# A change to a kernel

A Trainium2 kernel in Tile for eight cores. Each change is traced through the code before it is run; then its result is given, and at the end why.

## The inputs

From the reference program:

~~~python
D_MODEL = 1024
BATCH = 1
SEQ = 2048
DEPTH = 1
D_RNN = D_MODEL
RNN_BLOCKS = 16
RNN_BLOCK = D_RNN // RNN_BLOCKS
CONV_WIDTH = 4
LRU_C = 8.0
N_HEADS = 8
HEAD_DIM = D_MODEL // (2 * N_HEADS)
V_DIM = 2 * HEAD_DIM
D_QK = N_HEADS * 2 * HEAD_DIM
D_ATTN = N_HEADS * V_DIM
Q_BLOCK = 128
SPLIT_SIZES = (D_RNN, D_RNN, D_QK, D_QK, D_ATTN, D_ATTN, 2 * D_MODEL)
D_IN_TOTAL = sum(SPLIT_SIZES)
NORM_EPS = 1e-6
kernel_name = "hawk_diffattn_gated_parallel_block"
_first_inputs = setup_float32
_narrow_inputs = setup_float32
~~~

The reference program's inputs, by name, type and shape, before any split over the cores:

~~~text
x: bfloat16 [1, 2048, 1024]
pre_g: bfloat16 [1, 1024]
post_g: bfloat16 [1, 1024]
w_in: bfloat16 [1, 1024, 8192]
conv_w: bfloat16 [1, 4, 1024]
conv_b: bfloat16 [1, 1024]
lru_wa: bfloat16 [1, 16, 64, 64]
lru_ba: bfloat16 [1, 16, 64]
lru_wx: bfloat16 [1, 16, 64, 64]
lru_bx: bfloat16 [1, 16, 64]
lru_a: bfloat16 [1, 1024]
attn_lq1: bfloat16 [1, 64]
attn_lk1: bfloat16 [1, 64]
attn_lq2: bfloat16 [1, 64]
attn_lk2: bfloat16 [1, 64]
subln_g: bfloat16 [1, 128]
w_br_rnn: bfloat16 [1, 1024, 1024]
w_br_attn: bfloat16 [1, 1024, 1024]
w_out: bfloat16 [1, 1024, 1024]
~~~

## The kernel

This version passes the check below.

~~~python
import concourse.bass as bass
import concourse.tile as tile
from concourse import mybir
from concourse.kernels.custom_comms.mesh import (
    tile_mesh_allgather_device,
    tile_mesh_alltoall_device,
)
ALL = ("core_a", "core_b", "hbm")
F32 = mybir.dt.float32
BF = mybir.dt.bfloat16
ACT = mybir.ActivationFunctionType
ALU = mybir.AluOpType
AX = mybir.AxisListType
GROUPS = [list(range(8))]
EPS = 1e-6
LAM_INIT = 0.2
BOUND = 64.0
THR = (BOUND * 8.0) ** 2
def input_shard_spec():
    return {
        "conv_w": (None, None, ALL),
        "conv_b": (None, ALL),
        "lru_wa": (None, ALL, None, None),
        "lru_wx": (None, ALL, None, None),
        "lru_ba": (None, ALL, None),
        "lru_bx": (None, ALL, None),
        "lru_a": (None, ALL),
    }
def kernel(tc, ins, outs):
    nc = tc.nc
    out = outs[0]
    pid = nc.sync.partition_id()
    V, S, G, T = nc.vector, nc.scalar, nc.gpsimd, nc.tensor
    from contextlib import ExitStack
    with ExitStack() as st:
        cst = st.enter_context(tc.tile_pool(name="cst", bufs=1))
        big = st.enter_context(tc.tile_pool(name="big", bufs=1))
        ov = st.enter_context(tc.tile_pool(name="ov", bufs=1))
        wk = st.enter_context(tc.tile_pool(name="wk", bufs=2))
        sm = st.enter_context(tc.tile_pool(name="sm", bufs=4))
        pp = st.enter_context(tc.tile_pool(name="pp", bufs=2, space=bass.MemoryType.PSUM))
        ps_s = st.enter_context(tc.tile_pool(name="pss", bufs=2, space=bass.MemoryType.PSUM))
        ps_o = st.enter_context(tc.tile_pool(name="pso", bufs=2, space=bass.MemoryType.PSUM))
        ET = mybir.EngineType
        man = ExitStack()
        man.enter_context(tc.manual_schedule(engines={ET.PE, ET.SP, ET.Pool}))
        ug = [[ov.tile([128, 8, 4, 128], BF, name=f"ug{p}{h}", offset=p * 16384 + h * 8192) for h in range(2)] for p in range(2)]
        wgm = ov.tile([128, 8, 2048], BF, name="wgm", offset=32768)
        wA = ov.tile([128, 8, 6, 128], BF, name="wA", offset=81920)
        xo = big.tile([128, 2, 1024], BF, name="xo")
        for p in range(2):
            nc.sync.dma_start(out=xo[:, p, :], in_=ins["x"][0, bass.ds(pid * 128 + p * 1024, 128), :])
        wv = ins["w_in"].rearrange("o (t p) f -> p (o t) f", p=128)
        def load_wA(part):
            return nc.sync.dma_start(out=wA[:, :, part, :], in_=wv[:, :, bass.ds(pid * 128 + part * 1024, 128)])
        def load_wgm(c):
            return nc.sync.dma_start(out=wgm[:, :, c * 512:(c + 1) * 512], in_=wv[:, :, 6144 + c * 512:6144 + (c + 1) * 512])
        load_wA(2)
        load_wA(3)
        load_wgm(0)
        prm = cst.tile([32, 128], BF, name="prm")
        V.memset(prm[:], 0.0)
        S.dma_start(out=prm[0:8, :], in_=ins["pre_g"][0].rearrange("(t p) -> t p", p=128))
        S.dma_start(out=prm[8:12, :], in_=ins["conv_w"][0])
        S.dma_start(out=prm[12:13, :], in_=ins["conv_b"][:, :])
        S.dma_start(out=prm[13:14, :], in_=ins["lru_ba"][0].rearrange("g j -> (g j)").unsqueeze(0))
        G.dma_start(out=prm[14:15, :], in_=ins["lru_bx"][0].rearrange("g j -> (g j)").unsqueeze(0))
        G.dma_start(out=prm[15:16, :], in_=ins["lru_a"][:, :])
        G.dma_start(out=prm[16:17, :], in_=ins["subln_g"][:, :])
        ident = cst.tile([128, 128], BF, name="ident")
        G.memset(ident[:], 1.0)
        G.affine_select(out=ident[:], in_=ident[:], pattern=[[-1, 128]], compare_op=ALU.is_equal, fill=0.0, base=0, channel_multiplier=1)
        mhalf = cst.tile([128, 8], F32, name="mhalf")
        G.memset(mhalf[:], -0.5)
        def rsqrt(dst, src, n):
            G.tensor_tensor(dst, src, mhalf[:, 0:n], ALU.pow)
        qz = big.tile([128, 2, 2048], BF, name="qz")
        kz = big.tile([128, 2, 2048], BF, name="kz")
        lo, hi = slice(0, 64), slice(64, 128)
        V.memset(kz[hi, 0, :], 0.0)
        V.memset(kz[lo, 1, :], 0.0)
        uo = big.tile([128, 2, 8, 128], BF, name="uo")
        prmf = cst.tile([128, 32], F32, name="prmf")
        uns = []
        for p in range(2):
            sq = wk.tile([128, 1024], BF, tag="sq", name="sq", bufs=1)
            ss = sm.tile([128, 1], F32, tag="ss", name="ss")
            S.activation(sq[:], xo[:, p, :], ACT.Square, accum_out=ss[:])
            ms = sm.tile([128, 1], F32, tag="ms", name="ms")
            V.tensor_scalar(ms[:], ss[:], 1.0 / 1024, EPS, ALU.mult, ALU.add)
            rs = sm.tile([128, 1], F32, tag="rs", name="rs")
            rsqrt(rs[:], ms[:], 1)
            un = wk.tile([128, 1024], BF, tag="un", name="un")
            V.tensor_scalar(un[:], xo[:, p, :], rs[:], None, ALU.mult)
            uns.append(un)
        late = []
        with tc.collective(replica_groups=GROUPS, shared_outs=[ug[p][h][:] for p in range(2) for h in range(2)], sems=4, stream="u") as cc:
            incs = []
            for p in range(2):
                for h in range(2):
                    pt = ps_s.tile([128, 4, 128], BF, tag="s", name="pt")
                    for t in range(4):
                        T.transpose(pt[:, t, :], uns[p][:, (h * 4 + t) * 128:(h * 4 + t + 1) * 128], ident[:])
                    if p == 0 and h == 0:
                        ppr = pp.tile([128, 32], BF, tag="p", name="ppr")
                        T.transpose(ppr[:], prm[:], ident[0:32, 0:32])
                        V.tensor_copy(prmf[:], ppr[:])
                    V.tensor_tensor(uo[:, p, h * 4:h * 4 + 4, :], pt[:], prmf[:, h * 4:h * 4 + 4].unsqueeze(2).to_broadcast([128, 4, 128]), ALU.mult)
                    k = p * 2 + h
                    incs.append(cc.remote_dma_broadcast_einops(
                        ug[p][h][:].rearrange("p r t k -> p r (t k)"), uo[:, p, h * 4:h * 4 + 4, :].rearrange("p t k -> p (t k)"),
                        remote_sem=cc.sems[k], repeat="R p f -> S p R f"))
            trig = cc.last_trigger.ins.name
            for k in range(4):
                cc.wait_inc(cc.sems[k], incs[k], acquire=[ug[k // 2][k % 2][:]])
        for f, arg in ((load_wA, 0), (load_wA, 4), (load_wA, 5), (load_wA, 1), (load_wgm, 1), (load_wgm, 2), (load_wgm, 3)):
            ld = f(arg)
            if not late:
                tc.add_manual_dep(ld.ins, trig, mybir.DependencyInfo(mybir.DependencyClass.Sync, mybir.DependencyReason.DATA), reason="loads after the sends")
            late.append(ld)
        wg = cst.tile([128, 2, 128], BF, name="wg")
        V.memset(wg[:], 0.0)
        for i, n in enumerate(("lru_wa", "lru_wx")):
            for g in range(2):
                nc.sync.dma_start(out=wg[g * 64:(g + 1) * 64, i, g * 64:(g + 1) * 64], in_=ins[n][0, g])
        lam_in = cst.tile([128, 4, 64], BF, name="lam_in")
        for i, n in enumerate(("attn_lq1", "attn_lk1", "attn_lq2", "attn_lk2")):
            nc.sync.dma_start(out=lam_in[:, i, :], in_=ins[n][0, :].partition_broadcast(128))
        post_b = cst.tile([128, 1024], BF, name="post_b")
        nc.sync.dma_start(out=post_b[:], in_=ins["post_g"][0, :].partition_broadcast(128))
        G.memset(qz[hi, 0, :], 0.0)
        G.memset(qz[lo, 1, :], 0.0)
        for r in (64, 96):
            V.memset(kz[r:r + 1, 0, :], 1.0)
            V.memset(kz[r - 64:r - 63, 1, :], 1.0)
        bones = cst.tile([128, 128], BF, name="bones")
        G.memset(bones[:], 0.0)
        G.memset(bones[0:64, 0:64], 1.0)
        G.memset(bones[64:128, 64:128], 1.0)
        onec = cst.tile([128, 1], BF, name="onec")
        G.memset(onec[:], 1.0)
        xr = big.tile([128, 3 + 2048], BF, name="xr")
        G.memset(xr[:, 0:3], 0.0)
        va = big.tile([128, 16, 129], BF, name="va")
        G.memset(va[:, :, 128:129], 1.0)
        hb = cst.tile([128, 2], F32, name="hb")
        V.tensor_scalar(hb[:], prmf[:, 13:15], 0.5, None, ALU.mult)
        cwf = prmf[:, 8:12]
        ab = cst.tile([128, 4], F32, name="ab")
        S.activation(ab[:, 0:1], prmf[:, 15:16], ACT.Abs)
        S.activation(ab[:, 0:1], ab[:, 0:1], ACT.Exp, scale=-1.0)
        S.activation(ab[:, 0:1], ab[:, 0:1], ACT.Ln, bias=1.0)
        V.tensor_scalar(ab[:, 1:2], prmf[:, 15:16], -1.0, 0.0, ALU.mult, ALU.max)
        V.tensor_tensor(ab[:, 2:3], ab[:, 0:1], ab[:, 1:2], ALU.add)
        sp4 = cst.tile([128, 2], F32, name="sp4")
        V.tensor_scalar(sp4[:, 0:1], ab[:, 2:3], 4.0, None, ALU.mult)
        V.tensor_scalar(sp4[:, 1:2], ab[:, 2:3], -4.0, None, ALU.mult)
        subf = cst.tile([128, 1], F32, name="subf")
        V.tensor_scalar(subf[:], prmf[:, 16:17], (1.0 - LAM_INIT) * 0.5, None, ALU.mult)
        gt = big.tile([128, 2, 8, 256], BF, name="gt")
        def gm_unit(u):
            ps = pp.tile([128, 2, 256], F32, tag="p", name="ps")
            for j in range(2):
                col = (u * 2 + j) * 128
                for t in range(8):
                    T.matmul(ps[:, j, :], wgm[:, t, col:col + 128], uo[:, :, t, :], start=t == 0, stop=t == 7)
                if j == 0:
                    yield
            tg = wk.tile([128, 2, 256], BF, tag="tg", name="tg", bufs=1)
            S.activation(tg[:], ps[:], ACT.Tanh, scale=0.5)
            d = (u % 4) * 2
            V.tensor_scalar(gt[:, u // 4, d:d + 2, :], tg[:], 0.5, 0.5, ALU.mult, ALU.add)
            yield
        for u in range(2):
            for _ in gm_unit(u):
                pass
        def mm(ps, part, c, ts):
            for t in ts:
                T.matmul(ps, wA[:, t, part, :], ug[c // 2][t // 4][:, (c % 2) * 4:(c % 2) * 4 + 4, t % 4, :], start=t == 0, stop=t == 7)
        nmx = cst.tile([128, 2, 4], F32, name="nmx")
        def qk_mm(tiles, p, h):
            for cc_ in range(2):
                for n in range(2):
                    mm(tiles[cc_][:, n, :], 2 + n, p * 2 + cc_, range(h * 4, h * 4 + 4))
        def qk_evac(tiles, p):
            res = []
            for cc_ in range(2):
                c = p * 2 + cc_
                tk = slice(c * 512, (c + 1) * 512)
                for n, z in ((0, qz), (1, kz)):
                    ps = tiles[cc_][:, n, :]
                    V.tensor_copy(z[lo, 0, tk], ps[lo, :])
                    if n == 0:
                        V.tensor_copy(z[hi, 1, tk], ps[hi, :])
                    else:
                        S.copy(z[hi, 1, tk], ps[hi, :])
                    sqn = wk.tile([128, 512], BF, tag="sqn", name="sqn", bufs=4)
                    S.activation(sqn[:], ps, ACT.Square)
                    res.append((n, c, sqn))
            return res
        def qk_norm(res):
            for n, c, sqn in res:
                pn = ps_o.tile([128, 512], F32, tag="o", name="pn")
                T.matmul(pn[:], bones[:], sqn[:], start=True, stop=True)
                V.reduce_max(nmx[:, n, c:c + 1], pn[:], axis=AX.X)
        t0 = [ps_s.tile([128, 2, 512], F32, tag="s", name="pqk") for _ in range(2)]
        qk_mm(t0, 0, 0)
        qk_mm(t0, 0, 1)
        r0 = qk_evac(t0, 0)
        t1 = [ps_s.tile([128, 2, 512], F32, tag="s", name="pqk") for _ in range(2)]
        qk_mm(t1, 1, 0)
        qk_norm(r0)
        qk_mm(t1, 1, 1)
        r1 = qk_evac(t1, 1)
        sza = big.tile([128, 16, 128], BF, name="sza")
        def vza(u):
            ps = pp.tile([128, 2, 256], F32, tag="p", name="ps")
            for j in range(2):
                ti = u * 2 + j
                for t in range(8):
                    T.matmul(ps[:, j, :], ug[ti // 8][t // 4][:, ti % 8, t % 4, :], wA[:, t, 4:6, :], start=t == 0, stop=t == 7)
            ti = u * 2
            V.tensor_copy(va[:, ti:ti + 2, 0:128], ps[:, :, 0:128])
            tz = wk.tile([128, 2, 128], F32, tag="tz", name="tz")
            S.activation(tz[:], ps[:, :, 128:256], ACT.Tanh, scale=0.5)
            V.scalar_tensor_tensor(sza[:, ti:ti + 2, :], tz[:], 1.0, ps[:, :, 128:256], ALU.add, ALU.mult)
        yrs = big.tile([128, 8, 2, 128], BF, name="yrs")
        a = ov.tile([128, 2048], F32, name="a", offset=65536)
        m2 = ov.tile([128, 2048], F32, name="m2", offset=73728)
        bb = ov.tile([128, 2048], F32, name="bb", offset=94208)
        def xr_proj(c):
            ps = pp.tile([128, 512], F32, tag="p", name="ps")
            mm(ps[:], 0, c, range(8))
            V.tensor_copy(xr[:, 3 + c * 512:3 + (c + 1) * 512], ps[:])
            xc = wk.tile([128, 512], F32, tag="xc", name="xc", bufs=1)
            V.tensor_scalar(xc[:], xr[:, c * 512:c * 512 + 512], cwf[:, 0:1], prmf[:, 12:13], ALU.mult, ALU.add)
            for k in range(1, 3):
                V.scalar_tensor_tensor(xc[:], xr[:, c * 512 + k:c * 512 + k + 512], cwf[:, k:k + 1], xc[:], ALU.mult, ALU.add)
            xb = wk.tile([128, 512], BF, tag="xb", name="xb")
            V.scalar_tensor_tensor(xb[:], xr[:, c * 512 + 3:c * 512 + 515], cwf[:, 3:4], xc[:], ALU.mult, ALU.add)
            return xb
        def lru_in(c, xb):
            tk = slice(c * 512, (c + 1) * 512)
            pr = pp.tile([128, 512], F32, tag="p", name="pr")
            T.matmul(pr[:], wg[:, 0, :], xb[:], start=True, stop=True)
            tr = wk.tile([128, 512], F32, tag="tr", name="tr")
            S.activation(tr[:], pr[:], ACT.Tanh, bias=hb[:, 0:1], scale=0.5)
            pi = pp.tile([128, 512], F32, tag="p", name="pi")
            T.matmul(pi[:], wg[:, 1, :], xb[:], start=True, stop=True)
            ti_ = wk.tile([128, 512], F32, tag="ti", name="ti_", bufs=1)
            S.activation(ti_[:], pi[:], ACT.Tanh, bias=hb[:, 1:2], scale=0.5)
            S.activation(a[:, tk], tr[:], ACT.Exp, bias=sp4[:, 1:2], scale=sp4[:, 1:2])
            th = wk.tile([128, 512], F32, tag="th", name="th", bufs=1)
            S.activation(th[:], tr[:], ACT.Tanh, bias=sp4[:, 0:1], scale=sp4[:, 0:1])
            V.tensor_tensor(tr[:], a[:, tk], a[:, tk], ALU.mult)
            V.scalar_tensor_tensor(m2[:, tk], tr[:], 1.0, th[:], ALU.add, ALU.mult)
            V.scalar_tensor_tensor(bb[:, tk], ti_[:], 1.0, xb[:], ALU.add, ALU.mult)
        xbs = {}
        for step in ("x0", "x1", "n", "v0", "l0", "v1", "x2", "l1", "v2", "x3", "l2", "v3", "v4", "l3", "v5", "v6", "v7"):
            k = step[1:]
            if step == "n":
                qk_norm(r1)
                nm2 = cst.tile([128, 4], F32, name="nm2")
                V.tensor_reduce(nm2[:, 0:2], nmx[:], AX.X, ALU.max)
                V.tensor_tensor(nm2[:, 2:3], nm2[:, 0:1], nm2[:, 1:2], ALU.mult)
                okb = cst.tile([128, 1], BF, name="okb")
                V.tensor_scalar(okb[:], nm2[:, 2:3], THR, None, ALU.is_le)
            elif step[0] == "x":
                xbs[k] = xr_proj(int(k))
            elif step[0] == "l":
                lru_in(int(k), xbs[k])
                if k == "0":
                    pk = ps_o.tile([1, 1], F32, tag="o", name="pk")
                    T.matmul(pk[:], okb[:], onec[:], start=True, stop=True)
                    oki = cst.tile([1, 1], mybir.dt.int32, name="oki")
                    V.tensor_copy(oki[:], pk[:])
            else:
                vza(int(k))
        lam_t = cst.tile([128, 64], F32, name="lam_t")
        lam_s = cst.tile([128, 4], F32, name="lam_s")
        for i in range(2):
            V.scalar_tensor_tensor(lam_t[:], lam_in[:, 2 * i, :], 1.0, lam_in[:, 2 * i + 1, :], ALU.mult, ALU.mult, accum_out=lam_s[:, i:i + 1])
        S.activation(lam_s[:, 0:2], lam_s[:, 0:2], ACT.Exp)
        V.tensor_tensor(lam_s[:, 2:3], lam_s[:, 0:1], lam_s[:, 1:2], ALU.subtract)
        lam = cst.tile([128, 1], F32, name="lam")
        V.tensor_scalar(lam[:], lam_s[:, 2:3], LAM_INIT, None, ALU.add)
        man.close()
        nok = nc.values_load(oki[0:1, 0:1], min_val=0, max_val=128)
        with tc.If(nok < 128, preferred_fallthrough_block=False):
            nmz = big.tile([128, 2, 128], BF, name="nmz")
            V.memset(nmz[:], 0.0)
            for i in range(16):
                qs = slice(i * 128, (i + 1) * 128)
                nk = (i + 1) * 128
                nch = (nk + 511) // 512
                mx = sm.tile([128, 2, 4], F32, tag="mx", name="mx")
                for c in range(2):
                    for ch in range(nch):
                        w = min(512, nk - ch * 512)
                        ps = pp.tile([128, 512], F32, tag="p", name="ps")
                        last = ch == nch - 1
                        T.matmul(ps[:, 0:w], qz[:, c, qs], kz[:, c, ch * 512:ch * 512 + w], start=True, stop=True)
                        if last:
                            dm = wk.tile([128, 128], F32, tag="dm", name="dm")
                            V.tensor_copy(dm[:], ps[:, w - 128:w])
                            G.affine_select(out=dm[:], in_=dm[:], pattern=[[-1, 128]], compare_op=ALU.is_ge, fill=-3e38, base=0, channel_multiplier=1)
                            V.reduce_max(mx[:, c, ch:ch + 1], dm[:], axis=AX.X)
                            if w > 128:
                                m1 = sm.tile([128, 1], F32, tag="m1", name="m1")
                                V.reduce_max(m1[:], ps[:, 0:w - 128], axis=AX.X)
                                V.tensor_tensor(mx[:, c, ch:ch + 1], mx[:, c, ch:ch + 1], m1[:], ALU.max)
                        else:
                            V.reduce_max(mx[:, c, ch:ch + 1], ps[:], axis=AX.X)
                nf = sm.tile([128, 2], F32, tag="nf", name="nf")
                V.tensor_reduce(nf[:], mx[:, :, 0:nch], AX.X, ALU.max, negate=True)
                for c in range(2):
                    r = 64 - 64 * c
                    V.tensor_copy(nmz[:, c, r:r + 1], nf[:, c:c + 1])
                    V.tensor_tensor(nmz[:, c, r + 32:r + 33], nf[:, c:c + 1], nmz[:, c, r:r + 1], ALU.subtract)
                    pm = ps_o.tile([128, 128], BF, tag="o", name="pm")
                    T.transpose(pm[:], nmz[:, c, :], ident[:])
                    for rr in (r, r + 32):
                        V.tensor_copy(qz[rr:rr + 1, c, qs], pm[rr:rr + 1, :])
        man2 = ExitStack()
        man2.enter_context(tc.manual_schedule(engines={ET.PE, ET.SP}))
        W = {}
        def rnn_out():
            S.activation(m2[:], m2[:], ACT.Sqrt)
            h = m2
            for c in range(4):
                tk = slice(c * 512, (c + 1) * 512)
                V.scalar_tensor_tensor(bb[:, tk], bb[:, tk], 0.5, m2[:, tk], ALU.mult, ALU.mult)
                V.tensor_tensor_scan(h[:, tk], a[:, tk], bb[:, tk], 0.0 if c == 0 else h[:, c * 512 - 1:c * 512], ALU.mult, ALU.add)
                ps = pp.tile([128, 512], F32, tag="p", name="ps")
                mm(ps[:], 1, c, range(4))
                yield
                mm(ps[:], 1, c, range(4, 8))
                tz2 = wk.tile([128, 512], F32, tag="tz2", name="tz2", bufs=1)
                S.activation(tz2[:], ps[:], ACT.Tanh, scale=0.5)
                V.scalar_tensor_tensor(tz2[:], tz2[:], 1.0, ps[:], ALU.add, ALU.mult)
                s0 = (c % 2) * 4
                V.scalar_tensor_tensor(
                    yrs[:, s0:s0 + 4, c // 2, :], h[:, tk].rearrange("p (s k) -> p s k", s=4), 0.5,
                    tz2[:].rearrange("p (s k) -> p s k", s=4), ALU.mult, ALU.mult)
                yield
            W["yrv"] = ov.tile([128, 8, 2, 128], BF, name="yrv", offset=90112)
            tile_mesh_alltoall_device(
                tc, W["yrv"][:].rearrange("p r a k -> p r (a k)"), yrs[:].rearrange("p r a k -> p r (a k)"), replica_groups=GROUPS, stream="r")
            for n, o, s in (("wbr", 0, "w_br_rnn"), ("wba", 16384, "w_br_attn"), ("wo", 65536, "w_out")):
                W[n] = ov.tile([128, 8, 1024], BF, name=n, offset=o)
                nc.sync.dma_start(out=W[n][:], in_=ins[s].rearrange("o (t p) f -> p (o t) f", p=128))
        def gms():
            for u in range(2, 8):
                yield from gm_unit(u)
        def br_r():
            trg = W["trg"] = ov.tile([128, 8, 256], BF, name="trg", offset=81920)
            for d2 in range(4):
                ps = pp.tile([128, 2, 256], F32, tag="p", name="ps")
                for j in range(2):
                    dt = d2 * 2 + j
                    for e in range(8):
                        T.matmul(ps[:, j, :], W["wbr"][:, e, dt * 128:(dt + 1) * 128], W["yrv"][:, e, :, :], start=e == 0, stop=e == 7)
                    if j == 0:
                        yield
                V.tensor_tensor(trg[:, d2 * 2:d2 * 2 + 2, :], ps[:], gt[:, 0, d2 * 2:d2 * 2 + 2, :], ALU.mult)
                yield
        yas = [big.tile([128, 8, 128], BF, name=f"yas{p}") for p in range(2)]
        yav = [big.tile([128, 8, 128], BF, name=f"yav{p}") for p in range(2)]
        def tail(p):
            pk_ = slice(p * 128, (p + 1) * 128)
            mT = ov.tile([128, 8, 128], BF, name=f"mT{p}", offset=86016 + p * 2048)
            for d4 in range(2):
                ps = pp.tile([128, 4, 128], F32, tag="p", name="ps")
                for j in range(4):
                    dt = d4 * 4 + j
                    for e in range(8):
                        T.matmul(ps[:, j, :], W["wba"][:, e, dt * 128:(dt + 1) * 128], yav[p][:, e, :], start=e == 0, stop=e == 7)
                    if j == 1:
                        yield
                tm = wk.tile([128, 4, 128], F32, tag="tm", name="tm", bufs=1)
                V.tensor_tensor(tm[:], ps[:], gt[:, 1, d4 * 4:d4 * 4 + 4, pk_], ALU.mult)
                V.tensor_tensor(mT[:, d4 * 4:d4 * 4 + 4, :], tm[:], W["trg"][:, d4 * 4:d4 * 4 + 4, pk_], ALU.add)
                yield
            yy = wk.tile([128, 2, 512], F32, tag="yy", name="yy", bufs=1)
            s2 = sm.tile([128, 2], F32, tag="s2", name="s2")
            ysq = wk.tile([128, 512], BF, tag="sq", name="ysq", bufs=1)
            for n in range(2):
                ps = pp.tile([128, 512], F32, tag="p", name="ps")
                for dt in range(8):
                    T.matmul(ps[:], mT[:, dt, :], W["wo"][:, dt, n * 512:(n + 1) * 512], start=dt == 0, stop=dt == 7)
                    if dt == 3:
                        yield
                S.activation(ysq[:], ps[:], ACT.Square, accum_out=s2[:, n:n + 1])
                V.tensor_tensor(yy[:, n, :], ps[:], post_b[:, n * 512:(n + 1) * 512], ALU.mult)
                if n == 0:
                    yield
            ss = sm.tile([128, 1], F32, tag="ss", name="ss")
            V.tensor_tensor(ss[:], s2[:, 0:1], s2[:, 1:2], ALU.add)
            ms = sm.tile([128, 1], F32, tag="ms", name="ms")
            V.tensor_scalar(ms[:], ss[:], 1.0 / 1024, EPS, ALU.mult, ALU.add)
            rs = sm.tile([128, 1], F32, tag="rs", name="rs")
            rsqrt(rs[:], ms[:], 1)
            ot = wk.tile([128, 1024], BF, tag="un", name="ot")
            V.scalar_tensor_tensor(ot[:], yy[:].rearrange("p n f -> p (n f)"), rs[:], xo[:, p, :], ALU.mult, ALU.add)
            og = ov.tile([128, 8, 1024], BF, name=f"og{p}", offset=32768 + p * 16384)
            tile_mesh_allgather_device(tc, og[:], ot[:], "R p f -> S p R f", replica_groups=GROUPS, stream=f"o{p}")
            nc.sync.dma_start(
                out=out[0, p * 1024:(p + 1) * 1024, :].rearrange("(r k) f -> k r f", r=8), in_=og[:]
            )
            yield
        batches = [(i, j0, min(4, i + 1 - j0)) for i in range(16) for j0 in range(0, i + 1, 4)]
        pts, pos = {}, {}
        def emit_S(b):
            i, j0, n = batches[b]
            qs = slice(i * 128, (i + 1) * 128)
            ps = ps_s.tile([128, 4, 2, 128], F32, tag="s", name="ps")
            for jj in range(n):
                j = j0 + jj
                for c in range(2):
                    T.matmul(ps[:, jj, c, :], kz[:, c, j * 128:(j + 1) * 128], qz[:, c, qs], start=True, stop=True)
            pt = wk.tile([128, 4, 2, 128], BF, tag="pt", name="pt", bufs=3)
            S.activation(pt[:, 0:n], ps[:, 0:n], ACT.Exp, scale=0.125)
            if j0 + n == i + 1:
                G.affine_select(out=pt[:, n - 1], in_=pt[:, n - 1], pattern=[[0, 2], [1, 128]], compare_op=ALU.is_ge, fill=0.0, base=0, channel_multiplier=-1)
            pts[b] = pt
        def emit_AV(b):
            i, j0, n = batches[b]
            if j0 == 0:
                pos[i] = ps_o.tile([128, 2, 256], F32, tag="o", name="po")
            po, pt = pos[i], pts.pop(b)
            for jj in range(n):
                j = j0 + jj
                for c in range(2):
                    T.matmul(po[:, c, 0:129], pt[:, jj, c, :], va[:, j, :], start=j == 0 and c == 0, stop=j == i, skip_group_check=True)
            if j0 + n < i + 1:
                return None
            ri = sm.tile([128, 2], F32, tag="ri", name="ri")
            V.reciprocal(ri[:], po[:, :, 128])
            l2 = sm.tile([128, 1], F32, tag="l2", name="l2")
            V.tensor_tensor(l2[:], ri[:, 1:2], lam[:], ALU.mult)
            t2 = wk.tile([128, 128], F32, tag="t2", name="t2")
            V.tensor_scalar(t2[:], po[:, 1, 0:128], l2[:], None, ALU.mult)
            o = wk.tile([128, 128], F32, tag="o", name="o")
            V.scalar_tensor_tensor(o[:], po[:, 0, 0:128], ri[:, 0:1], t2[:], ALU.mult, ALU.subtract)
            osq = wk.tile([128, 128], F32, tag="osq", name="osq")
            ss = sm.tile([128, 1], F32, tag="ss", name="ss")
            V.scalar_tensor_tensor(osq[:], o[:], 1.0, o[:], ALU.mult, ALU.mult, accum_out=ss[:])
            ms = sm.tile([128, 1], F32, tag="ms", name="ms")
            V.tensor_scalar(ms[:], ss[:], 1.0 / 128, EPS, ALU.mult, ALU.add)
            rs = sm.tile([128, 1], F32, tag="rs", name="rs")
            rsqrt(rs[:], ms[:], 1)
            ya = wk.tile([128, 128], BF, tag="ya", name="ya", bufs=3)
            V.scalar_tensor_tensor(ya[:], o[:], rs[:], sza[:, i, :], ALU.mult, ALU.mult)
            return ya
        def emit_T(i, ya):
            pm = pp.tile([128, 128], BF, tag="p", name="pm")
            T.transpose(pm[:], ya[:], ident[:])
            V.tensor_scalar(yas[i // 8][:, i % 8, :], pm[:], subf[:], None, ALU.mult)
            if i % 8 == 7:
                tile_mesh_alltoall_device(tc, yav[i // 8][:], yas[i // 8][:], replica_groups=GROUPS, stream=f"a{i // 8}")
        def chain():
            yield from rnn_out()
            yield from gms()
            yield from br_r()
        fill = chain()
        quota, done, total = 0.0, 0, 28
        pend = []
        emit_S(0)
        for b in range(len(batches)):
            if b + 1 < len(batches):
                emit_S(b + 1)
            quota += 1.0 if b < 12 else 16.0 / 28
            while done < min(total, int(quota + 1e-6)):
                next(fill, None)
                done += 1
            ya = emit_AV(b)
            pend = [(d - 1, i, y) for d, i, y in pend]
            while pend and pend[0][0] <= 0:
                emit_T(*pend.pop(0)[1:])
            if ya is not None:
                pend.append((2, batches[b][0], ya))
        for _ in fill:
            pass
        t0_ = tail(0)
        next(t0_)
        next(t0_)
        next(t0_)
        for _, i, y in pend:
            emit_T(i, y)
        for _ in t0_:
            pass
        for _ in tail(1):
            pass
        man2.close()
~~~

## The check

Each version is built for the chip and then run in the instruction-level simulator with its race detector on. The run must end, and the outputs must be finite and agree with the reference within bounds. A version can fail by a data race, a semaphore race, a deadlock, NaN or inf, wrong values, a read of memory that it has not written, or a refusal by the build. The simulator fills memory that was never written with NaN and refuses most reads of bytes that still belong to an earlier tile. Tile gives a tile its slot at its first write; tiles of one tag take their slots in the order in which the code first writes them, while other ready work may be reordered; a deadlock over slots is found when the kernel is built.

## Change 1, to the kernel above

~~~diff
--- before.py
+++ after.py
@@ -1,10 +1,8 @@
 import concourse.bass as bass
 import concourse.tile as tile
 from concourse import mybir
-from concourse.kernels.custom_comms.mesh import (
-    tile_mesh_allgather_device,
-    tile_mesh_alltoall_device,
-)
+from concourse.kernels.custom_comms.mesh import tile_mesh_alltoall_device
+from concourse.replica_groups import get_cc_xor_peer_info
 ALL = ("core_a", "core_b", "hbm")
 F32 = mybir.dt.float32
 BF = mybir.dt.bfloat16
@@ -54,10 +52,11 @@
         def load_wA(part):
             return nc.sync.dma_start(out=wA[:, :, part, :], in_=wv[:, :, bass.ds(pid * 128 + part * 1024, 128)])
         def load_wgm(c):
-            return nc.sync.dma_start(out=wgm[:, :, c * 512:(c + 1) * 512], in_=wv[:, :, 6144 + c * 512:6144 + (c + 1) * 512])
+            c0, c1 = c
+            return nc.sync.dma_start(out=wgm[:, :, c0:c1], in_=wv[:, :, 6144 + c0:6144 + c1])
+        load_wgm((0, 256))
         load_wA(2)
         load_wA(3)
-        load_wgm(0)
         prm = cst.tile([32, 128], BF, name="prm")
         V.memset(prm[:], 0.0)
         S.dma_start(out=prm[0:8, :], in_=ins["pre_g"][0].rearrange("(t p) -> t p", p=128))
@@ -113,7 +112,7 @@
             trig = cc.last_trigger.ins.name
             for k in range(4):
                 cc.wait_inc(cc.sems[k], incs[k], acquire=[ug[k // 2][k % 2][:]])
-        for f, arg in ((load_wA, 0), (load_wA, 4), (load_wA, 5), (load_wA, 1), (load_wgm, 1), (load_wgm, 2), (load_wgm, 3)):
+        for f, arg in ((load_wA, 4), (load_wA, 5), (load_wA, 0), (load_wA, 1), (load_wgm, (256, 1024)), (load_wgm, (1024, 2048))):
             ld = f(arg)
             if not late:
                 tc.add_manual_dep(ld.ins, trig, mybir.DependencyInfo(mybir.DependencyClass.Sync, mybir.DependencyReason.DATA), reason="loads after the sends")
@@ -130,9 +129,6 @@
         nc.sync.dma_start(out=post_b[:], in_=ins["post_g"][0, :].partition_broadcast(128))
         G.memset(qz[hi, 0, :], 0.0)
         G.memset(qz[lo, 1, :], 0.0)
-        for r in (64, 96):
-            V.memset(kz[r:r + 1, 0, :], 1.0)
-            V.memset(kz[r - 64:r - 63, 1, :], 1.0)
         bones = cst.tile([128, 128], BF, name="bones")
         G.memset(bones[:], 0.0)
         G.memset(bones[0:64, 0:64], 1.0)
@@ -143,6 +139,11 @@
         G.memset(xr[:, 0:3], 0.0)
         va = big.tile([128, 16, 129], BF, name="va")
         G.memset(va[:, :, 128:129], 1.0)
+        half = cst.tile([128, 1], F32, name="half")
+        G.memset(half[:], 0.5)
+        for r in (64, 96):
+            G.memset(kz[r:r + 1, 0, :], 1.0)
+            G.memset(kz[r - 64:r - 63, 1, :], 1.0)
         hb = cst.tile([128, 2], F32, name="hb")
         V.tensor_scalar(hb[:], prmf[:, 13:15], 0.5, None, ALU.mult)
         cwf = prmf[:, 8:12]
@@ -171,9 +172,8 @@
             d = (u % 4) * 2
             V.tensor_scalar(gt[:, u // 4, d:d + 2, :], tg[:], 0.5, 0.5, ALU.mult, ALU.add)
             yield
-        for u in range(2):
-            for _ in gm_unit(u):
-                pass
+        for _ in gm_unit(0):
+            pass
         def mm(ps, part, c, ts):
             for t in ts:
                 T.matmul(ps, wA[:, t, part, :], ug[c // 2][t // 4][:, (c % 2) * 4:(c % 2) * 4 + 4, t % 4, :], start=t == 0, stop=t == 7)
@@ -228,54 +228,22 @@
         a = ov.tile([128, 2048], F32, name="a", offset=65536)
         m2 = ov.tile([128, 2048], F32, name="m2", offset=73728)
         bb = ov.tile([128, 2048], F32, name="bb", offset=94208)
-        def xr_proj(c):
-            ps = pp.tile([128, 512], F32, tag="p", name="ps")
-            mm(ps[:], 0, c, range(8))
-            V.tensor_copy(xr[:, 3 + c * 512:3 + (c + 1) * 512], ps[:])
-            xc = wk.tile([128, 512], F32, tag="xc", name="xc", bufs=1)
-            V.tensor_scalar(xc[:], xr[:, c * 512:c * 512 + 512], cwf[:, 0:1], prmf[:, 12:13], ALU.mult, ALU.add)
-            for k in range(1, 3):
-                V.scalar_tensor_tensor(xc[:], xr[:, c * 512 + k:c * 512 + k + 512], cwf[:, k:k + 1], xc[:], ALU.mult, ALU.add)
-            xb = wk.tile([128, 512], BF, tag="xb", name="xb")
-            V.scalar_tensor_tensor(xb[:], xr[:, c * 512 + 3:c * 512 + 515], cwf[:, 3:4], xc[:], ALU.mult, ALU.add)
-            return xb
-        def lru_in(c, xb):
-            tk = slice(c * 512, (c + 1) * 512)
-            pr = pp.tile([128, 512], F32, tag="p", name="pr")
-            T.matmul(pr[:], wg[:, 0, :], xb[:], start=True, stop=True)
-            tr = wk.tile([128, 512], F32, tag="tr", name="tr")
-            S.activation(tr[:], pr[:], ACT.Tanh, bias=hb[:, 0:1], scale=0.5)
-            pi = pp.tile([128, 512], F32, tag="p", name="pi")
-            T.matmul(pi[:], wg[:, 1, :], xb[:], start=True, stop=True)
-            ti_ = wk.tile([128, 512], F32, tag="ti", name="ti_", bufs=1)
-            S.activation(ti_[:], pi[:], ACT.Tanh, bias=hb[:, 1:2], scale=0.5)
-            S.activation(a[:, tk], tr[:], ACT.Exp, bias=sp4[:, 1:2], scale=sp4[:, 1:2])
-            th = wk.tile([128, 512], F32, tag="th", name="th", bufs=1)
-            S.activation(th[:], tr[:], ACT.Tanh, bias=sp4[:, 0:1], scale=sp4[:, 0:1])
-            V.tensor_tensor(tr[:], a[:, tk], a[:, tk], ALU.mult)
-            V.scalar_tensor_tensor(m2[:, tk], tr[:], 1.0, th[:], ALU.add, ALU.mult)
-            V.scalar_tensor_tensor(bb[:, tk], ti_[:], 1.0, xb[:], ALU.add, ALU.mult)
-        xbs = {}
-        for step in ("x0", "x1", "n", "v0", "l0", "v1", "x2", "l1", "v2", "x3", "l2", "v3", "v4", "l3", "v5", "v6", "v7"):
-            k = step[1:]
-            if step == "n":
-                qk_norm(r1)
-                nm2 = cst.tile([128, 4], F32, name="nm2")
-                V.tensor_reduce(nm2[:, 0:2], nmx[:], AX.X, ALU.max)
-                V.tensor_tensor(nm2[:, 2:3], nm2[:, 0:1], nm2[:, 1:2], ALU.mult)
-                okb = cst.tile([128, 1], BF, name="okb")
-                V.tensor_scalar(okb[:], nm2[:, 2:3], THR, None, ALU.is_le)
-            elif step[0] == "x":
-                xbs[k] = xr_proj(int(k))
-            elif step[0] == "l":
-                lru_in(int(k), xbs[k])
-                if k == "0":
-                    pk = ps_o.tile([1, 1], F32, tag="o", name="pk")
-                    T.matmul(pk[:], okb[:], onec[:], start=True, stop=True)
-                    oki = cst.tile([1, 1], mybir.dt.int32, name="oki")
-                    V.tensor_copy(oki[:], pk[:])
-            else:
-                vza(int(k))
+        for u in range(3):
+            vza(u)
+        qk_norm(r1)
+        nm2 = cst.tile([128, 4], F32, name="nm2")
+        V.tensor_reduce(nm2[:, 0:2], nmx[:], AX.X, ALU.max)
+        V.tensor_tensor(nm2[:, 2:3], nm2[:, 0:1], nm2[:, 1:2], ALU.mult)
+        okb = cst.tile([128, 1], BF, name="okb")
+        V.tensor_scalar(okb[:], nm2[:, 2:3], THR, None, ALU.is_le)
+        for u in range(3, 6):
+            vza(u)
+        pk = ps_o.tile([1, 1], F32, tag="o", name="pk")
+        T.matmul(pk[:], okb[:], onec[:], start=True, stop=True)
+        oki = cst.tile([1, 1], mybir.dt.int32, name="oki")
+        V.tensor_copy(oki[:], pk[:])
+        for u in range(6, 8):
+            vza(u)
         lam_t = cst.tile([128, 64], F32, name="lam_t")
         lam_s = cst.tile([128, 4], F32, name="lam_s")
         for i in range(2):
@@ -324,45 +292,88 @@
         man2 = ExitStack()
         man2.enter_context(tc.manual_schedule(engines={ET.PE, ET.SP}))
         W = {}
-        def rnn_out():
-            S.activation(m2[:], m2[:], ACT.Sqrt)
+        def xr_proj(c):
+            ps = pp.tile([128, 512], F32, tag="p", name="ps")
+            mm(ps[:], 0, c, range(4))
+            yield
+            mm(ps[:], 0, c, range(4, 8))
+            V.tensor_copy(xr[:, 3 + c * 512:3 + (c + 1) * 512], ps[:])
+            xc = wk.tile([128, 512], F32, tag="xc", name="xc", bufs=1)
+            V.tensor_scalar(xc[:], xr[:, c * 512:c * 512 + 512], cwf[:, 0:1], prmf[:, 12:13], ALU.mult, ALU.add)
+            for k in range(1, 3):
+                V.scalar_tensor_tensor(xc[:], xr[:, c * 512 + k:c * 512 + k + 512], cwf[:, k:k + 1], xc[:], ALU.mult, ALU.add)
+            xb = W[f"xb{c}"] = wk.tile([128, 512], BF, tag="xb", name="xb")
+            V.scalar_tensor_tensor(xb[:], xr[:, c * 512 + 3:c * 512 + 515], cwf[:, 3:4], xc[:], ALU.mult, ALU.add)
+            yield
+        def lru(c):
+            xb = W[f"xb{c}"]
+            tk = slice(c * 512, (c + 1) * 512)
+            pr = pp.tile([128, 512], F32, tag="p", name="pr")
+            T.matmul(pr[:], wg[:, 0, :], xb[:], start=True, stop=True)
+            tr = wk.tile([128, 512], F32, tag="tr", name="tr")
+            S.activation(tr[:], pr[:], ACT.Tanh, bias=hb[:, 0:1], scale=0.5)
+            pi = pp.tile([128, 512], F32, tag="p", name="pi")
+            T.matmul(pi[:], wg[:, 1, :], xb[:], start=True, stop=True)
+            ti_ = wk.tile([128, 512], F32, tag="ti", name="ti_", bufs=1)
+            S.activation(ti_[:], pi[:], ACT.Tanh, bias=hb[:, 1:2], scale=0.5)
+            S.activation(a[:, tk], tr[:], ACT.Exp, bias=sp4[:, 1:2], scale=sp4[:, 1:2])
+            th = wk.tile([128, 512], F32, tag="th", name="th", bufs=1)
+            S.activation(th[:], tr[:], ACT.Tanh, bias=sp4[:, 0:1], scale=sp4[:, 0:1])
+            V.tensor_tensor(tr[:], a[:, tk], a[:, tk], ALU.mult)
+            V.scalar_tensor_tensor(m2[:, tk], tr[:], 1.0, th[:], ALU.add, ALU.mult)
+            G.tensor_tensor(m2[:, tk], m2[:, tk], half[:].to_broadcast([128, 512]), ALU.pow)
+            V.scalar_tensor_tensor(bb[:, tk], ti_[:], 1.0, xb[:], ALU.add, ALU.mult)
+            V.scalar_tensor_tensor(bb[:, tk], bb[:, tk], 0.5, m2[:, tk], ALU.mult, ALU.mult)
             h = m2
-            for c in range(4):
-                tk = slice(c * 512, (c + 1) * 512)
-                V.scalar_tensor_tensor(bb[:, tk], bb[:, tk], 0.5, m2[:, tk], ALU.mult, ALU.mult)
-                V.tensor_tensor_scan(h[:, tk], a[:, tk], bb[:, tk], 0.0 if c == 0 else h[:, c * 512 - 1:c * 512], ALU.mult, ALU.add)
-                ps = pp.tile([128, 512], F32, tag="p", name="ps")
-                mm(ps[:], 1, c, range(4))
-                yield
-                mm(ps[:], 1, c, range(4, 8))
-                tz2 = wk.tile([128, 512], F32, tag="tz2", name="tz2", bufs=1)
-                S.activation(tz2[:], ps[:], ACT.Tanh, scale=0.5)
-                V.scalar_tensor_tensor(tz2[:], tz2[:], 1.0, ps[:], ALU.add, ALU.mult)
-                s0 = (c % 2) * 4
-                V.scalar_tensor_tensor(
-                    yrs[:, s0:s0 + 4, c // 2, :], h[:, tk].rearrange("p (s k) -> p s k", s=4), 0.5,
-                    tz2[:].rearrange("p (s k) -> p s k", s=4), ALU.mult, ALU.mult)
-                yield
+            V.tensor_tensor_scan(h[:, tk], a[:, tk], bb[:, tk], 0.0 if c == 0 else h[:, c * 512 - 1:c * 512], ALU.mult, ALU.add)
+        def zr_proj(c):
+            tk = slice(c * 512, (c + 1) * 512)
+            ps = pp.tile([128, 512], F32, tag="p", name="ps")
+            mm(ps[:], 1, c, range(4))
+            yield
+            mm(ps[:], 1, c, range(4, 8))
+            tz2 = wk.tile([128, 512], F32, tag="tz2", name="tz2", bufs=1)
+            S.activation(tz2[:], ps[:], ACT.Tanh, scale=0.5)
+            V.scalar_tensor_tensor(tz2[:], tz2[:], 1.0, ps[:], ALU.add, ALU.mult)
+            s0 = (c % 2) * 4
+            V.scalar_tensor_tensor(
+                yrs[:, s0:s0 + 4, c // 2, :], m2[:, tk].rearrange("p (s k) -> p s k", s=4), 0.5,
+                tz2[:].rearrange("p (s k) -> p s k", s=4), ALU.mult, ALU.mult)
+            yield
+        def rnn():
+            yield from xr_proj(0)
+            yield from xr_proj(1)
+            lru(0)
+            yield from xr_proj(2)
+            lru(1)
+            yield from xr_proj(3)
+            lru(2)
+            yield from zr_proj(0)
+            lru(3)
+            for c in range(1, 4):
+                yield from zr_proj(c)
             W["yrv"] = ov.tile([128, 8, 2, 128], BF, name="yrv", offset=90112)
             tile_mesh_alltoall_device(
                 tc, W["yrv"][:].rearrange("p r a k -> p r (a k)"), yrs[:].rearrange("p r a k -> p r (a k)"), replica_groups=GROUPS, stream="r")
-            for n, o, s in (("wbr", 0, "w_br_rnn"), ("wba", 16384, "w_br_attn"), ("wo", 65536, "w_out")):
+            for n, o, src in (("wbr", 0, "w_br_rnn"), ("wba", 16384, "w_br_attn"), ("wo", 65536, "w_out")):
                 W[n] = ov.tile([128, 8, 1024], BF, name=n, offset=o)
-                nc.sync.dma_start(out=W[n][:], in_=ins[s].rearrange("o (t p) f -> p (o t) f", p=128))
+                nc.sync.dma_start(out=W[n][:], in_=ins[src].rearrange("o (t p) f -> p (o t) f", p=128))
         def gms():
-            for u in range(2, 8):
+            for u in range(1, 8):
                 yield from gm_unit(u)
-        def br_r():
-            trg = W["trg"] = ov.tile([128, 8, 256], BF, name="trg", offset=81920)
-            for d2 in range(4):
-                ps = pp.tile([128, 2, 256], F32, tag="p", name="ps")
-                for j in range(2):
-                    dt = d2 * 2 + j
+        def br_r(p):
+            if p == 0:
+                W["trg"] = ov.tile([128, 2, 8, 128], BF, name="trg", offset=81920)
+            pk_ = slice(p * 128, (p + 1) * 128)
+            for d4 in range(2):
+                ps = pp.tile([128, 4, 128], F32, tag="p", name="ps")
+                for j in range(4):
+                    dt = d4 * 4 + j
                     for e in range(8):
-                        T.matmul(ps[:, j, :], W["wbr"][:, e, dt * 128:(dt + 1) * 128], W["yrv"][:, e, :, :], start=e == 0, stop=e == 7)
-                    if j == 0:
+                        T.matmul(ps[:, j, :], W["wbr"][:, e, dt * 128:(dt + 1) * 128], W["yrv"][:, e, p, :], start=e == 0, stop=e == 7)
+                    if j == 1:
                         yield
-                V.tensor_tensor(trg[:, d2 * 2:d2 * 2 + 2, :], ps[:], gt[:, 0, d2 * 2:d2 * 2 + 2, :], ALU.mult)
+                V.tensor_tensor(W["trg"][:, p, d4 * 4:d4 * 4 + 4, :], ps[:], gt[:, 0, d4 * 4:d4 * 4 + 4, pk_], ALU.mult)
                 yield
         yas = [big.tile([128, 8, 128], BF, name=f"yas{p}") for p in range(2)]
         yav = [big.tile([128, 8, 128], BF, name=f"yav{p}") for p in range(2)]
@@ -379,7 +390,7 @@
                         yield
                 tm = wk.tile([128, 4, 128], F32, tag="tm", name="tm", bufs=1)
                 V.tensor_tensor(tm[:], ps[:], gt[:, 1, d4 * 4:d4 * 4 + 4, pk_], ALU.mult)
-                V.tensor_tensor(mT[:, d4 * 4:d4 * 4 + 4, :], tm[:], W["trg"][:, d4 * 4:d4 * 4 + 4, pk_], ALU.add)
+                V.tensor_tensor(mT[:, d4 * 4:d4 * 4 + 4, :], tm[:], W["trg"][:, p, d4 * 4:d4 * 4 + 4, :], ALU.add)
                 yield
             yy = wk.tile([128, 2, 512], F32, tag="yy", name="yy", bufs=1)
             s2 = sm.tile([128, 2], F32, tag="s2", name="s2")
@@ -391,22 +402,37 @@
                     if dt == 3:
                         yield
                 S.activation(ysq[:], ps[:], ACT.Square, accum_out=s2[:, n:n + 1])
-                V.tensor_tensor(yy[:, n, :], ps[:], post_b[:, n * 512:(n + 1) * 512], ALU.mult)
+                V.scalar_tensor_tensor(yy[:, n, :], ps[:], 32.0, post_b[:, n * 512:(n + 1) * 512], ALU.mult, ALU.mult)
                 if n == 0:
                     yield
-            ss = sm.tile([128, 1], F32, tag="ss", name="ss")
-            V.tensor_tensor(ss[:], s2[:, 0:1], s2[:, 1:2], ALU.add)
             ms = sm.tile([128, 1], F32, tag="ms", name="ms")
-            V.tensor_scalar(ms[:], ss[:], 1.0 / 1024, EPS, ALU.mult, ALU.add)
+            V.tensor_scalar(ms[:], s2[:, 1:2], s2[:, 0:1], 1024.0 * EPS, ALU.add, ALU.add)
             rs = sm.tile([128, 1], F32, tag="rs", name="rs")
             rsqrt(rs[:], ms[:], 1)
             ot = wk.tile([128, 1024], BF, tag="un", name="ot")
-            V.scalar_tensor_tensor(ot[:], yy[:].rearrange("p n f -> p (n f)"), rs[:], xo[:, p, :], ALU.mult, ALU.add)
+            for n in range(2):
+                cs = slice(n * 512, (n + 1) * 512)
+                V.scalar_tensor_tensor(ot[:, cs], yy[:, n, :], rs[:], xo[:, p, cs], ALU.mult, ALU.add)
             og = ov.tile([128, 8, 1024], BF, name=f"og{p}", offset=32768 + p * 16384)
-            tile_mesh_allgather_device(tc, og[:], ot[:], "R p f -> S p R f", replica_groups=GROUPS, stream=f"o{p}")
-            nc.sync.dma_start(
-                out=out[0, p * 1024:(p + 1) * 1024, :].rearrange("(r k) f -> k r f", r=8), in_=og[:]
-            )
+            with tc.collective(replica_groups=GROUPS, shared_outs=[og[:]], sems=2, stream=f"o{p}") as cc:
+                for arm in tc.SwitchCoreId([ET.Pool], n=256):
+                    me = arm.logical % 8
+                    to = get_cc_xor_peer_info(arm.logical, me, node_id_4=arm.node_id_4)
+                    for n in range(2):
+                        cs = slice(n * 512, (n + 1) * 512)
+                        cc.remote_dma(og[:, me, cs], ot[:, cs], remote_sem=cc.sems[n], pid=to.peer_pid,
+                                      routing_id=to.peer_routing_id, dma_engine_mask=to.peer_dma_mask)
+                    if me == 0:
+                        inc = sum(
+                            bin(get_cc_xor_peer_info(arm.logical ^ r, r, node_id_4=arm.node_id_4).peer_dma_mask).count("1")
+                            for r in range(8))
+                        for n in range(2):
+                            cc.wait_inc(cc.sems[n], inc, acquire=[og[:, :, n * 512:(n + 1) * 512]])
+            for n in range(2):
+                cs = slice(n * 512, (n + 1) * 512)
+                nc.sync.dma_start(
+                    out=out[0, p * 1024:(p + 1) * 1024, cs].rearrange("(r k) f -> k r f", r=8), in_=og[:, :, cs]
+                )
             yield
         batches = [(i, j0, min(4, i + 1 - j0)) for i in range(16) for j0 in range(0, i + 1, 4)]
         pts, pos = {}, {}
@@ -459,35 +485,31 @@
             if i % 8 == 7:
                 tile_mesh_alltoall_device(tc, yav[i // 8][:], yas[i // 8][:], replica_groups=GROUPS, stream=f"a{i // 8}")
         def chain():
-            yield from rnn_out()
+            yield from rnn()
             yield from gms()
-            yield from br_r()
+            yield from br_r(0)
+            yield from tail(0)
         fill = chain()
-        quota, done, total = 0.0, 0, 28
         pend = []
         emit_S(0)
         for b in range(len(batches)):
             if b + 1 < len(batches):
                 emit_S(b + 1)
-            quota += 1.0 if b < 12 else 16.0 / 28
-            while done < min(total, int(quota + 1e-6)):
-                next(fill, None)
-                done += 1
+            next(fill, None)
             ya = emit_AV(b)
             pend = [(d - 1, i, y) for d, i, y in pend]
             while pend and pend[0][0] <= 0:
                 emit_T(*pend.pop(0)[1:])
             if ya is not None:
                 pend.append((2, batches[b][0], ya))
+        held = br_r(1)
+        next(held)
+        next(held)
+        for _, i, y in pend:
+            emit_T(i, y)
         for _ in fill:
             pass
-        t0_ = tail(0)
-        next(t0_)
-        next(t0_)
-        next(t0_)
-        for _, i, y in pend:
-            emit_T(i, y)
-        for _ in t0_:
+        for _ in held:
             pass
         for _ in tail(1):
             pass
~~~

### Trace

1. The hunks in order.
- Imports: `tile_mesh_allgather_device` goes, `get_cc_xor_peer_info` comes.
- `load_wgm` takes a column pair. Columns 0:256 load first, 256:1024 and 1024:2048 late. `load_wA(4)` becomes the first late load.
- The ones rows of `kz` (64, 96 of plane 0; 0, 32 of plane 1) move from `V.memset` to `G.memset`. `half` [128,1] F32 is new.
- Only `gm_unit(0)` runs early. `xr_proj` and the LRU move behind the `If`, `xr_proj` as a generator (tags p, xc, xb, tr, ti, th). The square root becomes `G.tensor_tensor(..., ALU.pow)`.
- `br_r(p)` is split by half; `trg` becomes [128,2,8,128].
- `tail`: the factor 32 enters `yy`, `ms` is formed in one instruction, `ot` in two halves. A hand-written `tc.collective` with `sems=2` fills `og`, and two output DMAs read it.
- `chain` includes `br_r(0)` and `tail(0)`; one `next(fill, None)` per batch; `held = br_r(1)`.

2. `wgm` columns. `gm_unit(0)` reads `col` 0 and 128, so 0..255, exactly the first load. `gm_unit(1)` reads 256..511, in the second load; unit 7 reads 1792..2047, in the third. Every column has its writer before its reader. `wA` parts 4, 5, 0, 1 all still load, and 2, 3 load early. Closed.

3. The `kz` rows. `V.memset(kz[hi, 0, :], 0.0)` comes first in the code, then `G.memset(kz[r:r + 1, 0, :], 1.0)`. Can the two engines swap? Tile orders overlapping writes with a semaphore. `qk_evac` writes `kz[lo, 0]` and `kz[hi, 1]`, which are disjoint from rows 64, 96 of plane 0 and 0, 32 of plane 1. Closed.

4. The recurrence. `m2` gets (a²+1)·tanh(x), with a = exp(-x), which is 1-a². The old `ACT.Sqrt` is replaced by a pow with `half`, filled with 0.5, broadcast along the free axis. All operands are F32 in SBUF, so GpSimd touches no PSUM. `bb` is scaled by 0.5·sqrt afterwards, and the scan takes `h[:, c * 512 - 1:c * 512]`, written by the previous `lru`. `lru(0)`..`lru(3)` run in ascending order, so the carry exists. Chunk c+1 of `m2` is not touched by chunk c. Closed.

5. Slots of `xb` (two). The order is x0, x1, l0, x2, l1, x3, l2, z0, l3. xb2 takes the slot of xb0 after `lru(0)`, xb3 that of xb1 after `lru(1)`. `zr_proj(0)` reads `m2` of chunk 0, finished by `lru(0)`; `zr_proj(1)` to (3) come after `lru(3)`. No cycle.

6. Chain trips. Batches number 4·1+4·2+4·3+4·4 = 40. Yields: `rnn` 16, `gms` 14 (30), `br_r(0)` 4 (34), `tail(0)` 8 (42). At trip 17 (b=16) `yrv` and the weights are issued. At trip 35 (b=34) `tail(0)` first reads `yav[0]`. Query 7 ends at b=11; its `pend` count of 2 makes `emit_T(7)` run at b=13, so its all-to-all precedes. The loop leaves `tail(0)` at yield 40, the end of `n == 0`, with no open `ps`. `held` then runs two trips, a whole `d4`, so again none is open. Within the loop at most one `p` tile is open across a yield, and `emit_T` uses the other of the two slots. No slot deadlock is visible.

7. Overlays. `yrv` at 90112..94208 lies in `wA` (81920..94208), last read by `zr_proj(3)`, before it. `trg` has 2·8·128·2 = 4096 bytes at 81920, ending at 86016 where `mT0` starts. `wo` covers `a` and `m2`, last read by `zr_proj(3)`. `og0` at 32768..49152 and `og1` at 49152..65536 lie in `wgm` (32768..65536), whose last reader is `gm_unit(7)`, before `tail(0)`. Closed.

8. `br_r(p)`: `yrv[:, e, p, :]` has 128 columns, `gt[:, 0, d4*4:+4, pk_]` is [128,4,128], and `ps` is 2 KiB, one bank. Each `j` group finishes before the next `start` clears the bits of the bank, as the Trainium skill's PSUM page requires for groups sharing a bank. `tail` reads `trg[:, p, ...]`, and `held` completes before `tail(1)`. Closed.

9. Norm. `ms` = s2[1] + s2[0] + 1024·EPS, so rs = (mean+EPS)^-0.5 / 32, and the 32 in `yy` restores it. The pointer scalar is a [128,1] F32 column beside an immediate, which the vector engine accepts. Closed.

10. The new collective. Each core runs its own arm: `me = arm.logical % 8`, then `to = get_cc_xor_peer_info(arm.logical, me, ...)`. The name and the later use `get_cc_xor_peer_info(arm.logical ^ r, r, ...)`, counted on the receiver, show that the peer is the first argument XOR the second. Core 0: 0^0 = 0. Core 3: 3^3 = 0. Core 7: 7^7 = 0. So each core issues two sends, one per column half, and both go to core 0, into `og[:, me, cs]`. No loop over peers exists. Question: does another core get its copy by any other line? `remote_dma` takes one `pid`, and the broadcast form is not used. None does.

11. Core 0. Slots 0..7 of `og` are filled by the eight senders, and `inc` sums the mask bits of the senders 0^r for r 0..7, per semaphore. Semaphore n counts only column half n, and `acquire` covers that half. Core 0 is consistent, and its output is complete.

12. Cores 1..7. `if me == 0:` gates both waits, so nothing waits on arrivals there, and nothing arrives. Question: is the read of `og` gated likewise? `nc.sync.dma_start(out=out[0, ..., cs]..., in_=og[:, :, cs])` stands outside the `SwitchCoreId` loop and outside any condition, so every core executes it. On core 3 no line has written `og0`: not a local copy, not a remote write. Its bytes 32768..49152 per partition last received `wgm` data from the three `load_wgm` DMAs. The DMA therefore reads bytes that still belong to the earlier tile `wgm`. `og1` repeats this with 49152..65536.

13. Could `shared_outs=[og[:]]` count as a write on each core? It names a destination for the handshake; the printed lines show no data written by it, and the simulator's rule goes by the bytes. The Trainium skill does not say how a collective marks its outputs. Whether only core 0's output is compared is also not printed; such a choice would excuse stale values on cores 1..7, but not the read itself.

14. Weighing. The riskiest local changes (the moved LRU, slots, overlays) close. One fault remains, on every schedule: cores 1..7 send `out` from an `og` that nothing filled there. The refused read is met at the first output DMA of `tail(0)`, ahead of any comparison of values. The forecast is a read of another tile's bytes; a pass remains possible if the collective's declaration hands `og` over and only core 0's output is compared.

Verdict before the run: it reads memory that it has not written, or goes out of bounds (chance of passing: 30 in 100).

### Result

The version read memory that it had not written, or went out of bounds.

~~~text
concourse.bass_interp.WorkerFailure: Worker process crashed during simulation: 4 (exit code 1), 8 (exit code 1)
Worker 4 raised RuntimeError: Attempt to read data for sbuf tensor og0_2908 (id: 394) accessed memory that's potentially conflicting with
- wgm_126 (line 46, id: 10)
(The other workers' errors are in this exception's `raised`, and on stderr.)
~~~

## Trying a fix

Steps 10 to 12 found it: worker 4's `og0` read conflicts with `wgm`, since all sends target core 0. This repair gives every core all eight slots and a wait before its ungated output read. Broadcasting each half does so; `tail(1)` shares the mended lines.

~~~diff
--- before.py
+++ after.py
@@ -416,17 +416,11 @@
             og = ov.tile([128, 8, 1024], BF, name=f"og{p}", offset=32768 + p * 16384)
             with tc.collective(replica_groups=GROUPS, shared_outs=[og[:]], sems=2, stream=f"o{p}") as cc:
-                for arm in tc.SwitchCoreId([ET.Pool], n=256):
-                    me = arm.logical % 8
-                    to = get_cc_xor_peer_info(arm.logical, me, node_id_4=arm.node_id_4)
-                    for n in range(2):
-                        cs = slice(n * 512, (n + 1) * 512)
-                        cc.remote_dma(og[:, me, cs], ot[:, cs], remote_sem=cc.sems[n], pid=to.peer_pid,
-                                      routing_id=to.peer_routing_id, dma_engine_mask=to.peer_dma_mask)
-                    if me == 0:
-                        inc = sum(
-                            bin(get_cc_xor_peer_info(arm.logical ^ r, r, node_id_4=arm.node_id_4).peer_dma_mask).count("1")
-                            for r in range(8))
-                        for n in range(2):
-                            cc.wait_inc(cc.sems[n], inc, acquire=[og[:, :, n * 512:(n + 1) * 512]])
+                oincs = []
+                for n in range(2):
+                    cs = slice(n * 512, (n + 1) * 512)
+                    oincs.append(cc.remote_dma_broadcast_einops(
+                        og[:, :, cs], ot[:, cs], remote_sem=cc.sems[n], repeat="R p f -> S p R f"))
+                for n in range(2):
+                    cc.wait_inc(cc.sems[n], oincs[n], acquire=[og[:, :, n * 512:(n + 1) * 512]])
             for n in range(2):
                 cs = slice(n * 512, (n + 1) * 512)
~~~

Each core now receives slots 0 to 7 of both column halves, and each output DMA follows the count of its own half, so no byte of `og` is left to `wgm`. The call form is the one that fills `ug`. New risk: its destination is a column slice of one shared tile, with a step between slots. A later fault in the moved recurrence or norm could also show; both closed in the trace, so a pass is likely. Chance of passing: 80 in 100.

The patched version passed the check.

The run confirms that all eight slots now reach every core before the output reads in both tails; it was not made on a chip. The patch cures the fault, since `og` is really filled. It gives up the gather to core 0 alone and the hand-written peer choice, and leaves `get_cc_xor_peer_info` imported but unused. Limiting the output loop to core 0 is another place to mend.

## Why change 1 failed

Deciding rule, from the check's text: most reads of bytes that still belong to an earlier tile are refused, the output DMA's read of `og` here among them. It holds on each core by itself, so what core 0 receives does not excuse a read elsewhere.

Before the change, `tile_mesh_allgather_device` filled `og` on every core, so the unconditional output read was safe.

On a chip, cores 1 to 7 would send old `wgm` bytes to their `out`. Whether `out` is one memory for all cores is not printed, so harm is unclear (not run).

The trace in hindsight. The forecast was right, by the true cause. Steps 10 and 12 decided it, and they hold on the destination of the sends and on the ungated read. Step 12 is false where it says that nothing waits on arrivals on cores 1 to 7 because `if me == 0:` gates both waits: `cc.wait_inc` executes no wait by default, and on cores 1 to 7 the output read after the join does wait for the announced count, which the join supplies without any data arriving. So those cores do not hang. Recounted and agreeing: 40 batches, 42 yields, `emit_T(7)` at b=13, the stop at yield 40, `trg` at 4096 bytes.

Step 10 rested on the helper's name and its second use, since its body is not printed. Step 13 left two doubts open. The message settles that `shared_outs=[og[:]]` does not make `og` written on a core that receives nothing. The patched version does not settle whether writing `out` from core 0 alone would satisfy the check, since it fills and writes it on every core.

To carry over. Where a library collective is replaced by hand-written sends, work out each core's destination by number, then check that on every core which later reads the buffer all the bytes of that read have been written, by sends or locally.
